# A change to a kernel

A Trainium2 kernel in raw Bass. Each change is traced through the code before it is run; then its result is given, and at the end why.

## The inputs

From the reference program:

~~~python
D_MODEL = 2048
BATCH = 1
SEQ = 256
DEPTH = 1
HEAD_DIM = 128
N_HEAD_SLOTS = 8
DILATED_GROUPS = ((128, 1), (512, 4), (2048, 16))
N_GROUPS = len(DILATED_GROUPS)
ATTN_WIDTH = N_HEAD_SLOTS * HEAD_DIM
POOL_WINDOWS = (2, 4, 8, 16)
N_POOL_GROUPS = len(POOL_WINDOWS)
POOL_WIDTH = D_MODEL // 2
POOL_GROUP = POOL_WIDTH // N_POOL_GROUPS
N_BRANCHES = 2
SPLIT_SIZES = (N_GROUPS * ATTN_WIDTH,
               N_GROUPS * ATTN_WIDTH,
               N_GROUPS * ATTN_WIDTH,
               ATTN_WIDTH,
               POOL_WIDTH,
               POOL_WIDTH,
               N_BRANCHES * D_MODEL)
IN_WIDTH = sum(SPLIT_SIZES)
DEEPNORM_ALPHA = (2.0 * DEPTH) ** 0.25
DEEPNORM_BETA = (8.0 * DEPTH) ** -0.25
LN_EPS = 1e-5
NEG_INF = -1e30
kernel_name = "hybrid_dilated_attn_pool_gated_deepnorm"
_drawn_inputs = setup_inputs
def setup_inputs(seed: int = 0) -> dict:
    key = jax.random.key(seed)
    ks = jax.random.split(key, 11)
    f32 = jnp.float32
    x = jax.random.normal(ks[0], (BATCH, SEQ, D_MODEL), f32)
    w_in = jax.random.normal(ks[1], (DEPTH, D_MODEL, IN_WIDTH), f32) * D_MODEL ** -0.5
    b_gate = jax.random.normal(ks[2], (DEPTH, N_BRANCHES * D_MODEL), f32) * 0.02
    w_pool = jax.random.normal(ks[3], (DEPTH, N_POOL_GROUPS, POOL_GROUP, POOL_GROUP), f32) * POOL_GROUP ** -0.5
    pool_scale = 1.0 + 0.02 * jax.random.normal(ks[4], (DEPTH, POOL_WIDTH), f32)
    w_proj_attn = jax.random.normal(ks[5], (DEPTH, ATTN_WIDTH, D_MODEL), f32) * ATTN_WIDTH ** -0.5 * DEEPNORM_BETA
    w_proj_pool = jax.random.normal(ks[6], (DEPTH, POOL_WIDTH, D_MODEL), f32) * POOL_WIDTH ** -0.5 * DEEPNORM_BETA
    w_out = jax.random.normal(ks[7], (DEPTH, D_MODEL, D_MODEL), f32) * D_MODEL ** -0.5 * DEEPNORM_BETA
    ln_gamma = 1.0 + 0.02 * jax.random.normal(ks[8], (DEPTH, D_MODEL), f32)
    ln_beta = 0.02 * jax.random.normal(ks[9], (DEPTH, D_MODEL), f32)
    return {"x": x, "w_in": w_in, "b_gate": b_gate, "w_pool": w_pool, "pool_scale": pool_scale,
            "w_proj_attn": w_proj_attn, "w_proj_pool": w_proj_pool, "w_out": w_out,
            "ln_gamma": ln_gamma, "ln_beta": ln_beta}
def setup_inputs(seed=0):
    import zlib
    import numpy as np
    out = dict(_drawn_inputs(seed))
    spreads = {}
    factors = {'b_gate': 8.0,
     'pool_scale': 8.0,
     'w_proj_attn': 3.109,
     'ln_gamma': 2.862,
     'ln_beta': 2.783}
    for name, (base, spread) in spreads.items():
        noise = np.random.default_rng([zlib.crc32(name.encode()), seed]).standard_normal(out[name].shape)
        drawn = base * np.exp(spread * noise) if base else spread * noise
        out[name] = __import__('jax').numpy.asarray(drawn.astype(out[name].dtype))
    for name, factor in factors.items():
        out[name] = (out[name] * factor).astype(out[name].dtype)
    return out
~~~

## The kernel

This version passes the check below. Parts that the changes do not touch are left out, as marked.

~~~python
from contextlib import ExitStack
import numpy as np
import concourse.bass as bass
from concourse import mybir
F32 = mybir.dt.float32
F32R = mybir.dt.float32r
ALU = mybir.AluOpType
ACT = mybir.ActivationFunctionType
P = 128
SEQ = 256
D_MODEL = 2048
HEADS = 8
HEAD_DIM = 128
DILATED = ((128, 1), (512, 4), (2048, 16))
GROUPS = len(DILATED)
POOL_WINDOWS = (2, 4, 8, 16)
POOL_GROUP = 256
POOL_WIDTH = D_MODEL // 2
POOL_TILES = POOL_WIDTH // P
POOL_STEPS = 4
POOL_COEFS = POOL_STEPS + 1
LN_EPS = 1e-5
ALPHA = 2.0 ** 0.25
SCALE = HEAD_DIM ** -0.5
NEG_INF = -1e30
TT = SEQ // P
KT = D_MODEL // P
OT = D_MODEL // P
HALF = KT // 2
CHUNK = KT * P
RING = 3
AHEAD = 2
WARM_UP = 8
KEEP_UP = 10
PIECES = tuple((k, k + 2) for k in range(0, KT, 2))
ABREAST = RING
SIDE_BY_SIDE = 5
BY_CHUNK = 3
APART = (ABREAST - 1, ABREAST)
PIECE_COLS = SEQ + ABREAST * P
A_STEPS, A_CHUNKS = HEADS, 12
B_STEPS, B_CHUNKS = 4, 12
A_BANKED = A_CHUNKS - GROUPS
POOL_MAP = A_STEPS * A_CHUNKS
B_FIRST = POOL_MAP + 1
C_FIRST = B_FIRST + B_STEPS * B_CHUNKS
CHUNKS = C_FIRST + OT
BLOCK = 512
ROWS = 5
BLOCKS = D_MODEL // BLOCK
BLOCK_CHUNKS = OT // BLOCKS
BLOCK_KT = KT // BLOCK_CHUNKS
FROM = 1
V_FIRST, Z_ATTN, U_POOL, Z_POOL = 6, 9, 10, 11
SCORES_AFTER, SOFTMAX_SUM, PT_AFTER, PT_SPLIT = 6, 7, 8, 9
assert V_FIRST % RING == 0 and GROUPS == RING
KEYS = SEQ + (GROUPS - 1) * P
PT_BANKS = 2
PAD = 16
LINE = 512
FIRST_TOGETHER, A_TOGETHER, B_TOGETHER = 2, 1, 1
assert all(dilation % TT == 0 for _, dilation in DILATED[1:])
TOKENS = np.arange(SEQ).reshape(P, TT).T.reshape(-1)
def banked(n, j):
    if n == 0:
        return j - min(max(j - V_FIRST, 0), GROUPS)
    return A_STEPS * A_BANKED + n - B_FIRST + j
def banked_per(n):
    return A_BANKED if n == 0 else B_CHUNKS
def layer_kernel(nc, first_d, x_d, stream_d, bias_d, scale_d, gamma_d, rows_d, row_kind_d, ident_d, mask_d,
                 coef_d, inv_d, beta_d, out_d):
    with ExitStack() as ctx:
        def sem(name):
            return ctx.enter_context(nc.semaphore(name))
        def psum(name, shape):
            return ctx.enter_context(nc.psum_tensor(name, shape, F32))
        arena = ctx.enter_context(nc.sbuf_tensor("arena", [P, 206 * 256], F32))
# ... lines 78 to 80 left out
        def place(at, items):
            made = []
            for name, shape, dt in items:
                made.append(nc.alloc_sbuf_tensor_at(name, [P] + shape, dt, offset=at))
                at += 4 * int(np.prod(shape))
            return at, made
# ... lines 87 to 105 left out
        at, (szp, corr, gate_f, th_gate, gate, mixed_f, sum_f) = place(at_szp, [
            ("szp", [POOL_TILES, SEQ], F32), ("corr", [2, SEQ], F32), ("gate_f", [2, SEQ], F32),
            ("th_gate", [2, SEQ], F32), ("gate", [2, SEQ], F32), ("mixed_f", [SEQ], F32),
            ("sum_f", [SEQ], F32)])
        at_phase = at
        end_a, (q_hi, q_lo, keys, v_hi, v_lo, mask, s_sb, pt, mixed_corr, silu_za,
                qk_f, u_pad, pool_a, pool_b, inv) = place(at_phase, [
                    ("q_hi", [GROUPS, SEQ], F32R), ("q_lo", [GROUPS, SEQ], F32R),
                    ("keys", [GROUPS, 2, SEQ], F32R),
                    ("v_hi", [TT, GROUPS * P], F32R),
                    ("v_lo", [TT, GROUPS * P], F32R), ("mask", [TT, KEYS], F32),
# ... lines 117 to 137 left out
        proj_ps = psum("proj_ps", [P, 2, 512])
        attn_ps = psum("attn_ps", [P, 4 * 512])
        value_ps = psum("value_ps", [P, 512])
        mixed_ps = psum("mixed_ps", [P, 512])
        v_ps = (attn_ps[:, 1536:1536 + GROUPS * P], value_ps[:, 0:GROUPS * P])
        proj_pair = attn_ps[:, 0:1024].rearrange("p (b c) -> p b c", b=2)
        def block_sum(c, t):
            return (value_ps, mixed_ps)[t] if c % 2 == 0 else attn_ps[:, (2 + t) * 512:(3 + t) * 512]
        HALF_BLOCK = BLOCK // 2
# ... lines 147 to 160 left out
        lo_split = sem("lo_split")
        chunk_done = sem("chunk_done")
        act_evac = sem("act_evac")
        tanh_done = sem("tanh_done")
        proj_free = sem("proj_free")
# ... lines 166 to 171 left out
        v_hi_done = sem("v_hi_done")
        v_split = sem("v_split")
        pt_ready = sem("pt_ready")
        pt_hi_done = sem("pt_hi_done")
        pt_split = sem("pt_split")
# ... lines 177 to 181 left out
        pool_ready = sem("pool_ready")
        yp_f_ready = sem("yp_f_ready")
        yp_hi_done = sem("yp_hi_done")
        yp_split = sem("yp_split")
# ... lines 186 to 199 left out
        N_CONSTS = 6
        CONSTS = 16 * N_CONSTS
# ... lines 202 to 223 left out
        def apart(j):
            return attn_ps[:, (j - APART[0]) * 512:(j - APART[0] + 1) * 512]
# ... lines 226 to 255 left out
        def _(pe):
            mm, turn = nc.tensor.matmul, nc.tensor.transpose
            ring_hi = w_hi[:, :, :].rearrange("p r c -> p (r c)")
            ring_lo = w_lo[:, :, :].rearrange("p r c -> p (r c)")
            def product(out, a_hi, a_lo, b_hi, b_lo, first=True, last=True):
                mm(out, a_hi, b_hi, start=first, stop=False)
                mm(out, a_hi, b_lo, start=False, stop=False)
                return mm(out, a_lo, b_hi, start=False, stop=last)
# ... lines 264 to 273 left out
            def chunk(n, j, i, per, moving, together=A_TOGETHER):
                slot = (n + j) % RING
                for half in range(2):
                    pe.wait_ge(lo_split, 2 * (n + j) + half + 1 + i * (2 * per))
                    for k in range(half * HALF, (half + 1) * HALF, together):
                        done = k_tiles(slot, range(k, k + together), moving)
                done.then_inc(chunk_done, 1)
            def next_bank(n, j, i):
                pe.wait_ge(proj_free, FROM + banked(n, j) + i * banked_per(n))
            def from_x(bank):
                return lambda k: (proj_ps[:, bank, :], xt[:, k, :, :], k == 0, k == KT - 1)
# ... lines 285 to 298 left out
            def first_chunks():
                for q in range(SIDE_BY_SIDE):
                    for n in range(ABREAST):
                        first_part(n, q)
                for n in range(ABREAST):
                    for q in range(SIDE_BY_SIDE, len(PIECES)):
                        done = first_part(n, q)
                    done.then_inc(chunk_done, 1)
            def scores(i):
                pe.wait_ge(qk_split, i * (2 * GROUPS) + 2 * GROUPS)
                pe.wait_ge(pt_split, FROM + i * PT_BANKS)
                for t in range(TT):
                    q = slice(t * P, (t + 1) * P)
                    out = attn_ps[:, t * 512:(t + 1) * 512].rearrange("p (a c) -> p a c", a=2)
                    for g in range(1, GROUPS):
                        cols = slice((g - 1) * P, g * P)
                        mm(out[:, :, cols], q_hi[:, g, q], keys[:, g, :, q], start=True, stop=False)
                        mm(out[:, 1, cols], q_lo[:, g, q], keys[:, g, 0, q], start=False, stop=True)
                for t in range(TT):
                    q = slice(t * P, (t + 1) * P)
                    done = product(attn_ps[:, 1024 + t * SEQ:1024 + (t + 1) * SEQ], q_hi[:, 0, q], q_lo[:, 0, q],
                                   keys[:, 0, 0, :], keys[:, 0, 1, :])
                done.then_inc(scores_ready, 1)
            def turn_probs(i):
                pe.wait_ge(consts_landed, CONSTS)
                pe.wait_ge(probs_ready, i * 2 + 2)
                for kt in range(TT):
                    for t in range(TT):
                        done = turn(attn_ps[:, kt * SEQ + t * P:kt * SEQ + (t + 1) * P],
                                    s_sb[:, t, kt * P:(kt + 1) * P], ident[:, :])
                done.then_inc(pt_ready, 1)
                for g in range(1, GROUPS):
                    for t in range(TT):
                        done = turn(attn_ps[:, g * SEQ + SEQ + t * P:g * SEQ + SEQ + (t + 1) * P],
                                    s_sb[:, t, (g + 1) * P:(g + 2) * P], ident[:, :])
                done.then_inc(pt_ready, 1)
            def values(j, i):
                n = V_FIRST + j
                pe.wait_ge(lo_split, 2 * n + 2 + i * (2 * A_CHUNKS))
                if j == 0:
                    pe.wait_ge(v_split, FROM + i * TT)
                before, upto = j * KT // GROUPS, (j + 1) * KT // GROUPS
                for k in range(before, upto):
                    cols = slice(k * GROUPS * P, (k + 1) * GROUPS * P)
                    for t in range(TT):
                        tokens = slice(t * P, (t + 1) * P)
                        done = product(v_ps[t][:, :], xt[:, k, 0, tokens], xt[:, k, 1, tokens],
                                       ring_hi[:, cols], ring_lo[:, cols], k == 0, k == KT - 1)
                    if j > 0 and k == before:
                        done.then_inc(chunk_done, 1)
                if j == GROUPS - 1:
                    done.then_inc(chunk_done, 1)
            def mix(i):
                pe.wait_ge(pt_split, FROM + i * PT_BANKS + PT_BANKS)
                pe.wait_ge(v_split, FROM + i * TT + TT)
                pe.wait_ge(mixed_free, FROM + i)
                out = mixed_ps[:, :].rearrange("p (a q) -> p a q", a=2)
                tiles = [(0, 0)] + [(g, kt) for g in range(1, GROUPS) for kt in range(TT)] + [(0, 1)]
                for g, kt in tiles:
                    v = slice(g * P, (g + 1) * P)
                    if g == 0:
                        queries, bank, cols = slice(0, SEQ), 0, slice(kt * SEQ, (kt + 1) * SEQ)
                    else:
                        queries, bank = slice(kt * P, (kt + 1) * P), 1
                        cols = slice((g - 1) * SEQ + kt * P, (g - 1) * SEQ + (kt + 1) * P)
                    mm(out[:, :, queries], v_hi[:, kt, v], pt[:, bank, :, cols],
                       start=(g, kt) == tiles[0], stop=False)
                    done = mm(out[:, 1, queries], v_lo[:, kt, v], pt[:, bank, 0, cols],
                              start=False, stop=(g, kt) == tiles[-1])
                done.then_inc(mixed_ready, 1)
# ... lines 369 to 372 left out
            def pool_map():
                pe.wait_ge(lo_split, 2 * POOL_MAP + 2)
                pe.wait_ge(pool_split, POOL_TILES)
                slot = POOL_MAP % RING
                for g in range(POOL_TILES // 2):
                    for m in range(2):
                        for kk in range(2):
                            cols = slice((g * 2 + kk) * POOL_GROUP + m * P, (g * 2 + kk) * POOL_GROUP + (m + 1) * P)
                            last = product(attn_ps[:, g * 512 + m * SEQ:g * 512 + (m + 1) * SEQ],
                                           w_hi[:, slot, cols], w_lo[:, slot, cols],
                                           p_hi[:, 2 * g + kk, :], p_lo[:, 2 * g + kk, :],
                                           first=(kk == 0), last=(kk == 1))
                    last.then_inc(pool_ready if g < POOL_TILES // 2 - 1 else chunk_done, 1)
            def head(i, first):
                for j in range(A_CHUNKS):
                    if first and j < ABREAST:
                        if j == 0:
                            first_chunks()
                    elif V_FIRST <= j < V_FIRST + GROUPS:
                        values(j - V_FIRST, i)
                    elif first and j in APART:
                        chunk(0, j, i, A_CHUNKS, lambda k: (apart(ABREAST), xt[:, k, :, :], k == 0, k == KT - 1),
                              FIRST_TOGETHER)
                    else:
                        chunk(0, j, i, A_CHUNKS, from_x(j % 2), FIRST_TOGETHER if first and j < V_FIRST else A_TOGETHER)
                    if not (first and j < ABREAST):
                        next_bank(0, j, i)
                    if j == SCORES_AFTER:
                        scores(i)
                    if j == PT_AFTER:
                        turn_probs(i)
            head(0, True)
            mix(0)
            with pe.Fori(1, A_STEPS - 1) as i:
                head(i, False)
                mix(i)
            head(A_STEPS - 1, False)
# ... lines 410 to 470 left out
        def _(act):
# ... lines 472 to 475 left out
            def split_hi(n, j, i, per):
                landed(act, n, j, i, per)
                if n or j >= RING or per:
                    act.wait_ge(chunk_done, FROM + n + j - AHEAD + i * per)
                for half in range(2):
                    hi_part((n + j) % RING, half)
            def correction(n, j, i, per, pair=False, own_bank=False):
                act.wait_ge(chunk_done, FROM + n + j + 1 + i * per)
                if pair:
                    act.wait_ge(proj_free, FROM + banked(n, j) - 2 + i * banked_per(n))
                    activation(corr_pair[:, :, :], proj_pair[:, :, SEQ:2 * SEQ], ACT.Copy).then_inc(act_evac, 1)
                else:
                    b = (n + j) % 2
                    source = (apart(j) if own_bank else proj_ps[:, b, :])[:, SEQ:2 * SEQ]
                    activation(corr[:, b, :], source, ACT.Copy).then_inc(act_evac, 1)
                act.wait_ge(proj_free, FROM + banked(n, j) + i * banked_per(n))
            for q, (before, upto) in enumerate(PIECES):
                act.wait_ge(piece_landed[q], 16)
# ... lines 494 to 499 left out
            def exp_probs(i):
                act.wait_ge(max_ready, i + 1)
                for t in range(TT):
                    activation(s_sb[:, t, :], s_sb[:, t, :], ACT.Exp, bias=nmax[:, t:t + 1], scale=SCALE,
                               accum_out=den[:, t:t + 1]).then_inc(exp_done, 1)
            def v_hi_parts(i):
                act.wait_ge(chunk_done, FROM + V_FIRST + GROUPS + i * A_CHUNKS)
                for t in range(TT):
                    activation(v_hi[:, t, :], v_ps[t][:, :], ACT.Copy).then_inc(v_hi_done, 1)
            def head(i, first):
                for j in range(A_CHUNKS):
                    if j == SOFTMAX_SUM:
                        exp_probs(i)
                    if j == PT_SPLIT:
                        for b in range(PT_BANKS):
                            act.wait_ge(pt_ready, i * PT_BANKS + b + 1)
                            activation(pt[:, b, 0, :], attn_ps[:, b * 512:(b + 1) * 512],
                                       ACT.Copy).then_inc(pt_hi_done, 1)
                    if not first or j > 0:
                        split_hi(0, j + AHEAD, i, A_CHUNKS)
                    if j == V_FIRST + GROUPS - 1:
                        v_hi_parts(i)
                    if j == Z_ATTN:
                        act.wait_ge(proj_free, FROM + banked(0, j) + i * A_BANKED)
                    if not V_FIRST <= j < V_FIRST + GROUPS:
                        correction(0, j, i, A_CHUNKS, own_bank=first and j in APART)
                    if j in (Z_ATTN, Z_POOL):
                        act.wait_ge(proj_free, FROM + banked(0, j) + 1 + i * A_BANKED)
                        z = int(j == Z_POOL)
                        activation(th_gate[:, z, :], gate_f[:, z, :], ACT.Tanh, scale=0.5).then_inc(tanh_done, 1)
            def mix_correction(i):
                act.wait_ge(mixed_ready, i + 1)
                activation(mixed_corr[:, :], mixed_ps[:, SEQ:2 * SEQ], ACT.Copy).then_inc(mixed_corr_done, 1)
            head(0, True)
            mix_correction(0)
            with act.Fori(1, A_STEPS - 1) as i:
                head(i, False)
                mix_correction(i)
            head(A_STEPS - 1, False)
            split_hi(POOL_MAP, AHEAD, 0, 0)
            act.wait_ge(chunk_done, FROM + POOL_MAP + 1)
            act.dma_start(res[:, :, :], x_d).then_inc(tail_landed, 16)
            mix_correction(A_STEPS - 1)
            for g in range(POOL_TILES // 2):
                act.wait_ge(yp_f_ready, g + 1)
                activation(yp[:, 2 * g:2 * g + 2, 0, :],
                           yp_f[:, g % 2, :].rearrange("p (m s) -> p m s", m=2), ACT.Copy).then_inc(yp_hi_done, 1)
            act.wait_ge(bias_ready, 1)
            with act.Fori(0, B_STEPS) as i:
# ... lines 549 to 578 left out
        def _(dve):
# ... lines 580 to 585 left out
                def add(self, ins):
                    ins.then_inc(vec, 1)
                    self.count += 1
                def link(self, ins):
                    self.add(ins)
                    self.ready()
# ... lines 592 to 594 left out
            def lo_part(slot, half):
                cols = slice(half * HALF * P, (half + 1) * HALF * P)
                tt(w_lo[:, slot, cols], w_raw[:, slot, cols], w_hi[:, slot, cols].bitcast(F32),
                   ALU.subtract).then_inc(lo_split, 1)
            def split_lo(n, j, i, per):
                slot = (n + j) % RING
                for half in range(2):
                    dve.wait_ge(hi_split, 2 * (n + j) + half + 1 + i * (2 * per))
                    lo_part(slot, half)
            def halves_summed(dst, n, j, i, own_bank=False):
                dve.wait_ge(act_evac, banked(n, j) + 1 + i * banked_per(n))
                source = (apart(j) if own_bank else proj_ps[:, (n + j) % 2, :])[:, 0:SEQ]
                tt(dst, source, corr[:, (n + j) % 2, :], ALU.add).then_inc(proj_free, 1)
            def freed(n, j, i):
                dve.wait_ge(proj_free, FROM + banked(n, j) + 1 + i * banked_per(n))
            nc.vector.memset(zeros[:, :].bitcast(F32), 0.0).then_inc(zeros_ready, 1)
            for q, (before, upto) in enumerate(PIECES):
# ... lines 612 to 623 left out
            def sigmoid(z, count, i, per):
                dve.wait_ge(tanh_done, count + i * per)
                chain.link(ts(gate[:, z, :], th_gate[:, z, :], 0.5, 0.5, ALU.mult, ALU.add))
# ... lines 627 to 645 left out
            def normalise(i):
                dve.wait_ge(exp_done, i * 2 + 2)
                chain.link(nc.vector.reciprocal(rden[:, 0:2], den[:, 0:2]))
                for t in range(TT):
                    ts(s_sb[:, t, :], s_sb[:, t, :], rden[:, t:t + 1], None, ALU.mult).then_inc(probs_ready, 1)
# ... lines 651 to 666 left out
            def in_halves(row):
                return row.rearrange("p (n a) -> p a n", a=TT)
            def tile_of(t, tile):
                return t[:, bass.ds(tile, 1), :].rearrange("p a s -> p (a s)")
            def split(src, parts, tile, signal):
                both = parts[:, bass.ds(tile, 1), :, :].rearrange("p a b s -> p (a b) s")
                chain.link(copy(both[:, 0, :], src))
                tt(both[:, 1, :], src, both[:, 0, :].bitcast(F32), ALU.subtract).then_inc(signal, 1)
            per_a = 28
            start_a = chain.count
            def head(i, first):
                for j in range(A_CHUNKS):
                    if j == SOFTMAX_SUM:
                        normalise(i)
                    if j == PT_SPLIT:
                        for b in range(PT_BANKS):
                            dve.wait_ge(pt_hi_done, i * PT_BANKS + b + 1)
                            tt(pt[:, b, 1, :], attn_ps[:, b * 512:(b + 1) * 512],
                               pt[:, b, 0, :].bitcast(F32), ALU.subtract).then_inc(pt_split, 1)
                    if j == Z_POOL:
                        freed(0, U_POOL, i)
                        pool(i)
                    if not first or j > 0:
                        split_lo(0, j + AHEAD, i, A_CHUNKS)
                    if j < V_FIRST:
                        g = j // 2
                        hi, lo = ((q_hi[:, g, :], q_lo[:, g, :]), (keys[:, g, 0, :], keys[:, g, 1, :]))[j % 2]
                        halves_summed(qk_f[:, j % 2, :], 0, j, i, own_bank=first and j in APART)
                        freed(0, j, i)
                        chain.link(copy(hi, qk_f[:, j % 2, :]))
                        tt(lo, qk_f[:, j % 2, :], hi.bitcast(F32),
                           ALU.subtract).then_inc(qk_split, 1)
                    if j == SCORES_AFTER:
                        masked_max(i)
                    if j == Z_ATTN:
                        halves_summed(gate_f[:, 0, :], 0, j, i)
                        sigmoid(0, 1, i, 2)
                        chain.add(tt(silu_za[:, :], gate_f[:, 0, :], gate[:, 0, :], ALU.mult))
                    if j == V_FIRST + GROUPS - 1:
                        for t in range(TT):
                            dve.wait_ge(v_hi_done, i * TT + t + 1)
                            tt(v_lo[:, t, :], v_ps[t][:, :], v_hi[:, t, :].bitcast(F32),
                               ALU.subtract).then_inc(v_split, 1)
                    if j == U_POOL:
                        dve.wait_ge(act_evac, banked(0, j) + 1 + i * banked_per(0))
                        main, rest = (row.rearrange("p (a n) -> p a n", a=TT)
                                      for row in (proj_ps[:, j % 2, 0:SEQ], corr[:, j % 2, :]))
                        tt(in_halves(u_pad[:, PAD:PAD + SEQ]), main, rest, ALU.add).then_inc(proj_free, 1)
                    if j == Z_POOL:
                        halves_summed(gate_f[:, 1, :], 0, j, i)
                        sigmoid(1, 2, i, 2)
                        chain.add(stt(out=tile_of(szp, i), in0=gate_f[:, 1, :],
                                      scalar=pool_scale[:, bass.ds(i, 1)], in1=gate[:, 1, :],
                                      op0=ALU.mult, op1=ALU.mult))
            def gated_mix(i):
                dve.wait_ge(mixed_corr_done, i + 1)
                tt(mixed_f[:, :], mixed_ps[:, 0:SEQ], mixed_corr[:, :], ALU.add).then_inc(mixed_free, 1)
                dve.wait_ge(mixed_free, FROM + i + 1)
                chain.link(tt(mixed_f[:, :], mixed_f[:, :], silu_za[:, :], ALU.mult))
                split(mixed_f[:, :], ya, i, y_split)
            head(0, True)
            gated_mix(0)
            assert chain.count - start_a == per_a, chain.count - start_a
            chain.count, chain.per = start_a, per_a
            with dve.Fori(1, A_STEPS - 1) as i:
                chain.i = i
                head(i, False)
                gated_mix(i)
            assert chain.count - start_a == per_a, chain.count - start_a
            chain.count, chain.i = start_a, A_STEPS - 1
            head(A_STEPS - 1, False)
# ... lines 738 to 740 left out
            assert chain.count - start_a == per_a, chain.count - start_a
            chain.count, chain.per = start_a + per_a * A_STEPS, 0
            for g in range(POOL_TILES // 2):
                if g < POOL_TILES // 2 - 1:
                    dve.wait_ge(pool_ready, g + 1)
                else:
                    dve.wait_ge(chunk_done, FROM + POOL_MAP + 1)
                if g >= 2:
                    dve.wait_ge(yp_split, g - 1)
                tt(yp_f[:, g % 2, :], attn_ps[:, g * 512:(g + 1) * 512],
                   szp[:, 2 * g:2 * g + 2, :].rearrange("p a s -> p (a s)"), ALU.mult).then_inc(yp_f_ready, 1)
                if g % 2 == 1:
                    for b in (g - 1, g):
                        dve.wait_ge(yp_hi_done, b + 1)
# ... lines 755 to 894 left out
def _tiles(w):
    k, n = w.shape
    return w.reshape(k // P, P, n // P, P).transpose(2, 1, 0, 3)
def _stream(w_in, w_pool, w_proj_attn, w_proj_pool, w_out):
    cols = _tiles(w_in)
    qkv = GROUPS * HEADS
    z_attn, u_pool, z_pool = 3 * qkv, 3 * qkv + HEADS, 3 * qkv + HEADS + POOL_TILES
    gates = z_pool + POOL_TILES
    stream = np.empty((CHUNKS, P, CHUNK), np.float32)
    n = 0
    for h in range(HEADS):
        order = [part * qkv + g * HEADS + h for g in range(GROUPS) for part in range(2)]
        order += [None] * GROUPS + [z_attn + h, u_pool + h, z_pool + h]
# ... lines 908 to 910 left out
        values = cols[2 * qkv + h:3 * qkv:HEADS].transpose(1, 2, 0, 3).reshape(P, GROUPS, CHUNK)
        stream[n + V_FIRST:n + V_FIRST + GROUPS] = values.transpose(1, 0, 2)
        n += A_CHUNKS
    stream[n] = w_pool.reshape(4, 2, P, POOL_GROUP).transpose(2, 0, 1, 3).reshape(P, CHUNK)
    n += 1
    attn, pool = _tiles(w_proj_attn), _tiles(w_proj_pool)
    last = w_out.reshape(BLOCK_CHUNKS, BLOCK_KT, P, BLOCKS, BLOCK).transpose(3, 0, 2, 1, 4)
    for d in range(OT):
        stream[n] = cols[gates + d].reshape(P, CHUNK)
# ... lines 920 to 928 left out
def kernel(x, w_in, b_gate, w_pool, pool_scale, w_proj_attn, w_proj_pool, w_out, ln_gamma, ln_beta):
# ... lines 930 to 936 left out
    stream = _stream(w_in, w_pool, w_proj_attn, w_proj_pool, w_out)
# ... lines 938 to 954 left out
    args = [nc.dram_tensor(k, v.shape, mybir.dt.from_np(v.dtype), kind="ExternalInput").ap()
            for k, v in arrays.items()]
    args.append(nc.dram_tensor("out_rows", (TT, P, D_MODEL), F32, kind="ExternalOutput").ap())
# ... lines 958 to 963 left out
~~~

## The check

Each version is built for the chip and then run in the instruction-level simulator with its race detector on. The run must end, and the outputs must be finite and agree with the reference within bounds. A version can fail by a data race, a semaphore race, a deadlock, NaN or inf, wrong values, a read of memory that it has not written, or a refusal by the build. The simulator fills memory that was never written with NaN and refuses most reads of bytes that still belong to an earlier tile.

## Change 1, to the kernel above

~~~diff
--- before.py
+++ after.py
@@ -38,10 +38,28 @@
 BY_CHUNK = 3
 APART = (ABREAST - 1, ABREAST)
 PIECE_COLS = SEQ + ABREAST * P
-A_STEPS, A_CHUNKS = HEADS, 12
+A_STEPS = HEADS
 B_STEPS, B_CHUNKS = 4, 12
-A_BANKED = A_CHUNKS - GROUPS
-POOL_MAP = A_STEPS * A_CHUNKS
+QK, V_GROUP, V_CHUNKS, V_TILES = 2 * GROUPS, 4, 4, 6
+A_BANKED = QK + 3
+def groups_by(h):
+    return -(-GROUPS * (h + 1) // V_GROUP)
+def has_values(h):
+    return groups_by(h) > groups_by(h - 1)
+def a_chunks(h):
+    return A_BANKED + V_CHUNKS * has_values(h)
+def z_attn_at(h):
+    return a_chunks(h) - 3
+START = [sum(a_chunks(h) for h in range(before)) for before in range(A_STEPS + 1)]
+POOL_MAP = START[A_STEPS]
+BANKED = [A_BANKED * h + (j if j < QK else max(j - (a_chunks(h) - A_BANKED), QK))
+          for h in range(A_STEPS) for j in range(a_chunks(h))]
+MAP_ORDER = (2, 3, 0, 1)
+def value_runs(group):
+    first = group * V_GROUP % V_TILES
+    fits = min(V_GROUP, V_TILES - first)
+    runs = [(0, first, fits)] + ([(fits, 0, V_GROUP - fits)] if fits < V_GROUP else [])
+    return [tuple(P * tile for tile in run) for run in runs]
 B_FIRST = POOL_MAP + 1
 C_FIRST = B_FIRST + B_STEPS * B_CHUNKS
 CHUNKS = C_FIRST + OT
@@ -51,9 +69,8 @@
 BLOCK_CHUNKS = OT // BLOCKS
 BLOCK_KT = KT // BLOCK_CHUNKS
 FROM = 1
-V_FIRST, Z_ATTN, U_POOL, Z_POOL = 6, 9, 10, 11
 SCORES_AFTER, SOFTMAX_SUM, PT_AFTER, PT_SPLIT = 6, 7, 8, 9
-assert V_FIRST % RING == 0 and GROUPS == RING
+VALUE_PARTS = [TT * sum(len(value_runs(g)) for g in range(before)) for before in range(groups_by(A_STEPS - 1) + 1)]
 KEYS = SEQ + (GROUPS - 1) * P
 PT_BANKS = 2
 PAD = 16
@@ -62,11 +79,13 @@
 assert all(dilation % TT == 0 for _, dilation in DILATED[1:])
 TOKENS = np.arange(SEQ).reshape(P, TT).T.reshape(-1)
 def banked(n, j):
-    if n == 0:
-        return j - min(max(j - V_FIRST, 0), GROUPS)
-    return A_STEPS * A_BANKED + n - B_FIRST + j
+    c = n + j
+    return BANKED[c] if c < POOL_MAP else A_STEPS * A_BANKED + c - B_FIRST
+def bank_of(n, j):
+    c = n + j
+    return BANKED[c] % 2 if c < POOL_MAP else c % 2
 def banked_per(n):
-    return A_BANKED if n == 0 else B_CHUNKS
+    return B_CHUNKS
 def layer_kernel(nc, first_d, x_d, stream_d, bias_d, scale_d, gamma_d, rows_d, row_kind_d, ident_d, mask_d,
                  coef_d, inv_d, beta_d, out_d):
     with ExitStack() as ctx:
@@ -112,8 +131,8 @@
                 qk_f, u_pad, pool_a, pool_b, inv) = place(at_phase, [
                     ("q_hi", [GROUPS, SEQ], F32R), ("q_lo", [GROUPS, SEQ], F32R),
                     ("keys", [GROUPS, 2, SEQ], F32R),
-                    ("v_hi", [TT, GROUPS * P], F32R),
-                    ("v_lo", [TT, GROUPS * P], F32R), ("mask", [TT, KEYS], F32),
+                    ("v_hi", [TT, V_TILES * P], F32R),
+                    ("v_lo", [TT, V_TILES * P], F32R), ("mask", [TT, KEYS], F32),
                     ("s_sb", [TT, KEYS], F32), ("pt", [PT_BANKS, 2, 512], F32R),
                     ("mixed_corr", [SEQ], F32), ("silu_za", [SEQ], F32),
                     ("qk_f", [2, SEQ], F32), ("u_pad", [PAD + SEQ], F32), ("pool_a", [PAD + SEQ], F32),
@@ -139,7 +158,7 @@
         attn_ps = psum("attn_ps", [P, 4 * 512])
         value_ps = psum("value_ps", [P, 512])
         mixed_ps = psum("mixed_ps", [P, 512])
-        v_ps = (attn_ps[:, 1536:1536 + GROUPS * P], value_ps[:, 0:GROUPS * P])
+        v_ps = (attn_ps[:, 1536:1536 + V_GROUP * P], value_ps[:, 0:V_GROUP * P])
         proj_pair = attn_ps[:, 0:1024].rearrange("p (b c) -> p b c", b=2)
         def block_sum(c, t):
             return (value_ps, mixed_ps)[t] if c % 2 == 0 else attn_ps[:, (2 + t) * 512:(3 + t) * 512]
@@ -255,8 +274,6 @@
         @block.tensor
         def _(pe):
             mm, turn = nc.tensor.matmul, nc.tensor.transpose
-            ring_hi = w_hi[:, :, :].rearrange("p r c -> p (r c)")
-            ring_lo = w_lo[:, :, :].rearrange("p r c -> p (r c)")
             def product(out, a_hi, a_lo, b_hi, b_lo, first=True, last=True):
                 mm(out, a_hi, b_hi, start=first, stop=False)
                 mm(out, a_hi, b_lo, start=False, stop=False)
@@ -332,30 +349,28 @@
                         done = turn(attn_ps[:, g * SEQ + SEQ + t * P:g * SEQ + SEQ + (t + 1) * P],
                                     s_sb[:, t, (g + 1) * P:(g + 2) * P], ident[:, :])
                 done.then_inc(pt_ready, 1)
-            def values(j, i):
-                n = V_FIRST + j
-                pe.wait_ge(lo_split, 2 * n + 2 + i * (2 * A_CHUNKS))
-                if j == 0:
-                    pe.wait_ge(v_split, FROM + i * TT)
-                before, upto = j * KT // GROUPS, (j + 1) * KT // GROUPS
-                for k in range(before, upto):
-                    cols = slice(k * GROUPS * P, (k + 1) * GROUPS * P)
+            def values(c, i):
+                group, n = groups_by(i) - 1, START[i] + QK + c
+                if c == 0:
+                    pe.wait_ge(v_split, FROM + VALUE_PARTS[group])
+                for kk in range(BLOCK_KT):
+                    k, cols = c * BLOCK_KT + kk, slice(kk * BLOCK, (kk + 1) * BLOCK)
+                    if kk % 2 == 0:
+                        pe.wait_ge(lo_split, 2 * n + kk // 2 + 1)
                     for t in range(TT):
                         tokens = slice(t * P, (t + 1) * P)
                         done = product(v_ps[t][:, :], xt[:, k, 0, tokens], xt[:, k, 1, tokens],
-                                       ring_hi[:, cols], ring_lo[:, cols], k == 0, k == KT - 1)
-                    if j > 0 and k == before:
-                        done.then_inc(chunk_done, 1)
-                if j == GROUPS - 1:
-                    done.then_inc(chunk_done, 1)
+                                       w_hi[:, n % RING, cols], w_lo[:, n % RING, cols], k == 0, k == KT - 1)
+                done.then_inc(chunk_done, 1)
             def mix(i):
                 pe.wait_ge(pt_split, FROM + i * PT_BANKS + PT_BANKS)
-                pe.wait_ge(v_split, FROM + i * TT + TT)
+                pe.wait_ge(v_split, FROM + VALUE_PARTS[groups_by(i)])
                 pe.wait_ge(mixed_free, FROM + i)
                 out = mixed_ps[:, :].rearrange("p (a q) -> p a q", a=2)
                 tiles = [(0, 0)] + [(g, kt) for g in range(1, GROUPS) for kt in range(TT)] + [(0, 1)]
                 for g, kt in tiles:
-                    v = slice(g * P, (g + 1) * P)
+                    tile = (i * GROUPS + g) % V_TILES
+                    v = slice(tile * P, (tile + 1) * P)
                     if g == 0:
                         queries, bank, cols = slice(0, SEQ), 0, slice(kt * SEQ, (kt + 1) * SEQ)
                     else:
@@ -373,8 +388,11 @@
             def pool_map():
                 pe.wait_ge(lo_split, 2 * POOL_MAP + 2)
                 pe.wait_ge(pool_split, POOL_TILES)
+                pe.wait_ge(v_split, FROM + VALUE_PARTS[-1])
                 slot = POOL_MAP % RING
-                for g in range(POOL_TILES // 2):
+                for g in MAP_ORDER:
+                    if g == 0:
+                        pe.wait_ge(pt_split, FROM + A_STEPS * PT_BANKS)
                     for m in range(2):
                         for kk in range(2):
                             cols = slice((g * 2 + kk) * POOL_GROUP + m * P, (g * 2 + kk) * POOL_GROUP + (m + 1) * P)
@@ -382,31 +400,32 @@
                                            w_hi[:, slot, cols], w_lo[:, slot, cols],
                                            p_hi[:, 2 * g + kk, :], p_lo[:, 2 * g + kk, :],
                                            first=(kk == 0), last=(kk == 1))
-                    last.then_inc(pool_ready if g < POOL_TILES // 2 - 1 else chunk_done, 1)
+                    last.then_inc(pool_ready if g != MAP_ORDER[-1] else chunk_done, 1)
             def head(i, first):
-                for j in range(A_CHUNKS):
+                for j in range(a_chunks(i)):
+                    n = START[i] + j
                     if first and j < ABREAST:
                         if j == 0:
                             first_chunks()
-                    elif V_FIRST <= j < V_FIRST + GROUPS:
-                        values(j - V_FIRST, i)
+                    elif QK <= j < z_attn_at(i):
+                        values(j - QK, i)
                     elif first and j in APART:
-                        chunk(0, j, i, A_CHUNKS, lambda k: (apart(ABREAST), xt[:, k, :, :], k == 0, k == KT - 1),
+                        chunk(n, 0, 0, 0, lambda k: (apart(ABREAST), xt[:, k, :, :], k == 0, k == KT - 1),
                               FIRST_TOGETHER)
                     else:
-                        chunk(0, j, i, A_CHUNKS, from_x(j % 2), FIRST_TOGETHER if first and j < V_FIRST else A_TOGETHER)
+                        chunk(n, 0, 0, 0, from_x(bank_of(n, 0)), FIRST_TOGETHER if first and j < QK else A_TOGETHER)
                     if not (first and j < ABREAST):
-                        next_bank(0, j, i)
+                        next_bank(n, 0, 0)
                     if j == SCORES_AFTER:
                         scores(i)
                     if j == PT_AFTER:
                         turn_probs(i)
-            head(0, True)
-            mix(0)
-            with pe.Fori(1, A_STEPS - 1) as i:
-                head(i, False)
-                mix(i)
-            head(A_STEPS - 1, False)
+                    if j == 0 and i > 0 and not has_values(i - 1):
+                        mix(i - 1)
+            for i in range(A_STEPS):
+                head(i, i == 0)
+                if has_values(i):
+                    mix(i)
             pool_map()
             mix(A_STEPS - 1)
             next_bank(B_FIRST, 0, 0)
@@ -485,8 +504,8 @@
                     act.wait_ge(proj_free, FROM + banked(n, j) - 2 + i * banked_per(n))
                     activation(corr_pair[:, :, :], proj_pair[:, :, SEQ:2 * SEQ], ACT.Copy).then_inc(act_evac, 1)
                 else:
-                    b = (n + j) % 2
-                    source = (apart(j) if own_bank else proj_ps[:, b, :])[:, SEQ:2 * SEQ]
+                    b = bank_of(n, j)
+                    source = (apart(n + j) if own_bank else proj_ps[:, b, :])[:, SEQ:2 * SEQ]
                     activation(corr[:, b, :], source, ACT.Copy).then_inc(act_evac, 1)
                 act.wait_ge(proj_free, FROM + banked(n, j) + i * banked_per(n))
             for q, (before, upto) in enumerate(PIECES):
@@ -503,45 +522,51 @@
                     activation(s_sb[:, t, :], s_sb[:, t, :], ACT.Exp, bias=nmax[:, t:t + 1], scale=SCALE,
                                accum_out=den[:, t:t + 1]).then_inc(exp_done, 1)
             def v_hi_parts(i):
-                act.wait_ge(chunk_done, FROM + V_FIRST + GROUPS + i * A_CHUNKS)
+                act.wait_ge(chunk_done, FROM + START[i] + z_attn_at(i))
                 for t in range(TT):
-                    activation(v_hi[:, t, :], v_ps[t][:, :], ACT.Copy).then_inc(v_hi_done, 1)
+                    for source, dst, width in value_runs(groups_by(i) - 1):
+                        activation(v_hi[:, t, dst:dst + width], v_ps[t][:, source:source + width],
+                                   ACT.Copy).then_inc(v_hi_done, 1)
+            def pt_hi_parts(i):
+                for b in range(PT_BANKS):
+                    act.wait_ge(pt_ready, i * PT_BANKS + b + 1)
+                    activation(pt[:, b, 0, :], attn_ps[:, b * 512:(b + 1) * 512],
+                               ACT.Copy).then_inc(pt_hi_done, 1)
             def head(i, first):
-                for j in range(A_CHUNKS):
+                for j in range(a_chunks(i)):
+                    n = START[i] + j
                     if j == SOFTMAX_SUM:
                         exp_probs(i)
                     if j == PT_SPLIT:
-                        for b in range(PT_BANKS):
-                            act.wait_ge(pt_ready, i * PT_BANKS + b + 1)
-                            activation(pt[:, b, 0, :], attn_ps[:, b * 512:(b + 1) * 512],
-                                       ACT.Copy).then_inc(pt_hi_done, 1)
+                        pt_hi_parts(i)
+                    if j == 0 and i > 0 and not has_values(i - 1):
+                        pt_hi_parts(i - 1)
                     if not first or j > 0:
-                        split_hi(0, j + AHEAD, i, A_CHUNKS)
-                    if j == V_FIRST + GROUPS - 1:
+                        split_hi(n, AHEAD, 0, 0)
+                    if j == z_attn_at(i) - 1 and has_values(i):
                         v_hi_parts(i)
-                    if j == Z_ATTN:
-                        act.wait_ge(proj_free, FROM + banked(0, j) + i * A_BANKED)
-                    if not V_FIRST <= j < V_FIRST + GROUPS:
-                        correction(0, j, i, A_CHUNKS, own_bank=first and j in APART)
-                    if j in (Z_ATTN, Z_POOL):
-                        act.wait_ge(proj_free, FROM + banked(0, j) + 1 + i * A_BANKED)
-                        z = int(j == Z_POOL)
+                    if not QK <= j < z_attn_at(i):
+                        correction(n, 0, 0, 0, own_bank=first and j in APART)
+                    if j in (z_attn_at(i), z_attn_at(i) + 2):
+                        act.wait_ge(proj_free, FROM + banked(n, 0) + 1)
+                        z = int(j > z_attn_at(i))
                         activation(th_gate[:, z, :], gate_f[:, z, :], ACT.Tanh, scale=0.5).then_inc(tanh_done, 1)
+                    if j == 0 and i > 0 and not has_values(i - 1):
+                        mix_correction(i - 1)
             def mix_correction(i):
                 act.wait_ge(mixed_ready, i + 1)
                 activation(mixed_corr[:, :], mixed_ps[:, SEQ:2 * SEQ], ACT.Copy).then_inc(mixed_corr_done, 1)
-            head(0, True)
-            mix_correction(0)
-            with act.Fori(1, A_STEPS - 1) as i:
-                head(i, False)
-                mix_correction(i)
-            head(A_STEPS - 1, False)
+            for i in range(A_STEPS):
+                head(i, i == 0)
+                if has_values(i):
+                    mix_correction(i)
+            pt_hi_parts(A_STEPS - 1)
             split_hi(POOL_MAP, AHEAD, 0, 0)
             act.wait_ge(chunk_done, FROM + POOL_MAP + 1)
             act.dma_start(res[:, :, :], x_d).then_inc(tail_landed, 16)
             mix_correction(A_STEPS - 1)
-            for g in range(POOL_TILES // 2):
-                act.wait_ge(yp_f_ready, g + 1)
+            for n, g in enumerate(MAP_ORDER):
+                act.wait_ge(yp_f_ready, n + 1)
                 activation(yp[:, 2 * g:2 * g + 2, 0, :],
                            yp_f[:, g % 2, :].rearrange("p (m s) -> p m s", m=2), ACT.Copy).then_inc(yp_hi_done, 1)
             act.wait_ge(bias_ready, 1)
@@ -603,8 +628,8 @@
                     lo_part(slot, half)
             def halves_summed(dst, n, j, i, own_bank=False):
                 dve.wait_ge(act_evac, banked(n, j) + 1 + i * banked_per(n))
-                source = (apart(j) if own_bank else proj_ps[:, (n + j) % 2, :])[:, 0:SEQ]
-                tt(dst, source, corr[:, (n + j) % 2, :], ALU.add).then_inc(proj_free, 1)
+                source = (apart(n + j) if own_bank else proj_ps[:, bank_of(n, j), :])[:, 0:SEQ]
+                tt(dst, source, corr[:, bank_of(n, j), :], ALU.add).then_inc(proj_free, 1)
             def freed(n, j, i):
                 dve.wait_ge(proj_free, FROM + banked(n, j) + 1 + i * banked_per(n))
             nc.vector.memset(zeros[:, :].bitcast(F32), 0.0).then_inc(zeros_ready, 1)
@@ -672,86 +697,89 @@
                 both = parts[:, bass.ds(tile, 1), :, :].rearrange("p a b s -> p (a b) s")
                 chain.link(copy(both[:, 0, :], src))
                 tt(both[:, 1, :], src, both[:, 0, :].bitcast(F32), ALU.subtract).then_inc(signal, 1)
-            per_a = 28
-            start_a = chain.count
+            def pt_lo_parts(i):
+                for b in range(PT_BANKS):
+                    dve.wait_ge(pt_hi_done, i * PT_BANKS + b + 1)
+                    tt(pt[:, b, 1, :], attn_ps[:, b * 512:(b + 1) * 512],
+                       pt[:, b, 0, :].bitcast(F32), ALU.subtract).then_inc(pt_split, 1)
+            def v_lo_parts(i):
+                group = groups_by(i) - 1
+                runs = value_runs(group)
+                for t in range(TT):
+                    dve.wait_ge(v_hi_done, VALUE_PARTS[group] + (t + 1) * len(runs))
+                    for source, dst, width in runs:
+                        tt(v_lo[:, t, dst:dst + width], v_ps[t][:, source:source + width],
+                           v_hi[:, t, dst:dst + width].bitcast(F32), ALU.subtract).then_inc(v_split, 1)
             def head(i, first):
-                for j in range(A_CHUNKS):
+                z_attn = z_attn_at(i)
+                for j in range(a_chunks(i)):
+                    n = START[i] + j
                     if j == SOFTMAX_SUM:
                         normalise(i)
                     if j == PT_SPLIT:
-                        for b in range(PT_BANKS):
-                            dve.wait_ge(pt_hi_done, i * PT_BANKS + b + 1)
-                            tt(pt[:, b, 1, :], attn_ps[:, b * 512:(b + 1) * 512],
-                               pt[:, b, 0, :].bitcast(F32), ALU.subtract).then_inc(pt_split, 1)
-                    if j == Z_POOL:
-                        freed(0, U_POOL, i)
+                        pt_lo_parts(i)
+                    if j == 0 and i > 0 and not has_values(i - 1):
+                        pt_lo_parts(i - 1)
+                    if j == z_attn + 2:
+                        freed(n - 1, 0, 0)
                         pool(i)
                     if not first or j > 0:
-                        split_lo(0, j + AHEAD, i, A_CHUNKS)
-                    if j < V_FIRST:
+                        split_lo(n, AHEAD, 0, 0)
+                    if j < QK:
                         g = j // 2
                         hi, lo = ((q_hi[:, g, :], q_lo[:, g, :]), (keys[:, g, 0, :], keys[:, g, 1, :]))[j % 2]
-                        halves_summed(qk_f[:, j % 2, :], 0, j, i, own_bank=first and j in APART)
-                        freed(0, j, i)
+                        halves_summed(qk_f[:, j % 2, :], n, 0, 0, own_bank=first and j in APART)
+                        freed(n, 0, 0)
                         chain.link(copy(hi, qk_f[:, j % 2, :]))
                         tt(lo, qk_f[:, j % 2, :], hi.bitcast(F32),
                            ALU.subtract).then_inc(qk_split, 1)
+                    if j == z_attn:
+                        halves_summed(gate_f[:, 0, :], n, 0, 0)
+                        sigmoid(0, 1, i, 2)
+                        chain.add(tt(silu_za[:, :], gate_f[:, 0, :], gate[:, 0, :], ALU.mult))
                     if j == SCORES_AFTER:
                         masked_max(i)
-                    if j == Z_ATTN:
-                        halves_summed(gate_f[:, 0, :], 0, j, i)
-                        sigmoid(0, 1, i, 2)
-                        chain.add(tt(silu_za[:, :], gate_f[:, 0, :], gate[:, 0, :], ALU.mult))
-                    if j == V_FIRST + GROUPS - 1:
-                        for t in range(TT):
-                            dve.wait_ge(v_hi_done, i * TT + t + 1)
-                            tt(v_lo[:, t, :], v_ps[t][:, :], v_hi[:, t, :].bitcast(F32),
-                               ALU.subtract).then_inc(v_split, 1)
-                    if j == U_POOL:
-                        dve.wait_ge(act_evac, banked(0, j) + 1 + i * banked_per(0))
+                    if j == z_attn - 1 and has_values(i):
+                        v_lo_parts(i)
+                    if j == z_attn + 1:
+                        dve.wait_ge(act_evac, banked(n, 0) + 1)
                         main, rest = (row.rearrange("p (a n) -> p a n", a=TT)
-                                      for row in (proj_ps[:, j % 2, 0:SEQ], corr[:, j % 2, :]))
+                                      for row in (proj_ps[:, bank_of(n, 0), 0:SEQ], corr[:, bank_of(n, 0), :]))
                         tt(in_halves(u_pad[:, PAD:PAD + SEQ]), main, rest, ALU.add).then_inc(proj_free, 1)
-                    if j == Z_POOL:
-                        halves_summed(gate_f[:, 1, :], 0, j, i)
+                    if j == z_attn + 2:
+                        halves_summed(gate_f[:, 1, :], n, 0, 0)
                         sigmoid(1, 2, i, 2)
                         chain.add(stt(out=tile_of(szp, i), in0=gate_f[:, 1, :],
                                       scalar=pool_scale[:, bass.ds(i, 1)], in1=gate[:, 1, :],
                                       op0=ALU.mult, op1=ALU.mult))
+                    if j == 0 and i > 0 and not has_values(i - 1):
+                        gated_mix(i - 1)
             def gated_mix(i):
                 dve.wait_ge(mixed_corr_done, i + 1)
                 tt(mixed_f[:, :], mixed_ps[:, 0:SEQ], mixed_corr[:, :], ALU.add).then_inc(mixed_free, 1)
                 dve.wait_ge(mixed_free, FROM + i + 1)
                 chain.link(tt(mixed_f[:, :], mixed_f[:, :], silu_za[:, :], ALU.mult))
                 split(mixed_f[:, :], ya, i, y_split)
-            head(0, True)
-            gated_mix(0)
-            assert chain.count - start_a == per_a, chain.count - start_a
-            chain.count, chain.per = start_a, per_a
-            with dve.Fori(1, A_STEPS - 1) as i:
-                chain.i = i
-                head(i, False)
-                gated_mix(i)
-            assert chain.count - start_a == per_a, chain.count - start_a
-            chain.count, chain.i = start_a, A_STEPS - 1
-            head(A_STEPS - 1, False)
+            for i in range(A_STEPS):
+                head(i, i == 0)
+                if has_values(i):
+                    gated_mix(i)
+            pt_lo_parts(A_STEPS - 1)
             split_lo(POOL_MAP, AHEAD, 0, 0)
             ts(half_bias[:, :], gate_bias[:, :], 0.5, None, ALU.mult).then_inc(bias_ready, 1)
             gated_mix(A_STEPS - 1)
-            assert chain.count - start_a == per_a, chain.count - start_a
-            chain.count, chain.per = start_a + per_a * A_STEPS, 0
-            for g in range(POOL_TILES // 2):
-                if g < POOL_TILES // 2 - 1:
-                    dve.wait_ge(pool_ready, g + 1)
+            for n, g in enumerate(MAP_ORDER):
+                if n < len(MAP_ORDER) - 1:
+                    dve.wait_ge(pool_ready, n + 1)
                 else:
                     dve.wait_ge(chunk_done, FROM + POOL_MAP + 1)
-                if g >= 2:
-                    dve.wait_ge(yp_split, g - 1)
+                if n >= 2:
+                    dve.wait_ge(yp_split, n - 1)
                 tt(yp_f[:, g % 2, :], attn_ps[:, g * 512:(g + 1) * 512],
                    szp[:, 2 * g:2 * g + 2, :].rearrange("p a s -> p (a s)"), ALU.mult).then_inc(yp_f_ready, 1)
-                if g % 2 == 1:
-                    for b in (g - 1, g):
-                        dve.wait_ge(yp_hi_done, b + 1)
+                if n % 2 == 1:
+                    for before, b in ((n - 1, MAP_ORDER[n - 1]), (n, g)):
+                        dve.wait_ge(yp_hi_done, before + 1)
                         tt(yp[:, 2 * b:2 * b + 2, 1, :], yp_f[:, b % 2, :].rearrange("p (m s) -> p m s", m=2),
                            yp[:, 2 * b:2 * b + 2, 0, :].bitcast(F32), ALU.subtract).then_inc(yp_split, 1)
             per_b = 4 * 5
@@ -904,13 +932,16 @@
     n = 0
     for h in range(HEADS):
         order = [part * qkv + g * HEADS + h for g in range(GROUPS) for part in range(2)]
-        order += [None] * GROUPS + [z_attn + h, u_pool + h, z_pool + h]
+        order += [None] * (a_chunks(h) - A_BANKED) + [z_attn + h, u_pool + h, z_pool + h]
         for j, tile in enumerate(order):
             if tile is not None:
                 stream[n + j] = cols[tile].reshape(P, CHUNK)
-        values = cols[2 * qkv + h:3 * qkv:HEADS].transpose(1, 2, 0, 3).reshape(P, GROUPS, CHUNK)
-        stream[n + V_FIRST:n + V_FIRST + GROUPS] = values.transpose(1, 0, 2)
-        n += A_CHUNKS
+        if has_values(h):
+            group = range(V_GROUP * (groups_by(h) - 1), V_GROUP * groups_by(h))
+            values = cols[[2 * qkv + tile % GROUPS * HEADS + tile // GROUPS for tile in group]]
+            values = values.transpose(1, 2, 0, 3).reshape(P, V_CHUNKS, CHUNK)
+            stream[n + QK:n + QK + V_CHUNKS] = values.transpose(1, 0, 2)
+        n += a_chunks(h)
     stream[n] = w_pool.reshape(4, 2, P, POOL_GROUP).transpose(2, 0, 1, 3).reshape(P, CHUNK)
     n += 1
     attn, pool = _tiles(w_proj_attn), _tiles(w_proj_pool)
~~~

### Trace

1. Hunks in order.
 - Constants: `A_CHUNKS` becomes `a_chunks(h)`, and `START`, `BANKED`, `MAP_ORDER`, `value_runs` are added.
 - `VALUE_PARTS` replaces `V_FIRST` and the other position names.
 - `banked`, `bank_of`, `banked_per`: PSUM bank and `proj_free` counting.
 - `v_hi`, `v_lo` grow from 384 to 768 columns per token tile.
 - `v_ps` becomes 512 wide in `attn_ps` bank 3 and `value_ps`.
 - PE: `values`, `mix`, `pool_map` and `head`, with the loop unrolled.
 - ACT: `correction`, `v_hi_parts`, `pt_hi_parts`, `head`, and the pool tail order.
 - DVE: `halves_summed`, `pt_lo_parts`, `v_lo_parts`, `head`, the chain counts and the pool tail.
 - `_stream`: value chunks of four tiles.

2. Counts. `groups_by` for h = 0..7 is 1, 2, 3, 3, 4, 5, 6, 6, so `has_values` fails only for 3 and 7. Chunks per head are 13, 13, 13, 9, 13, 13, 13, 9. `START` is 0, 13, 26, 39, 48, 61, 74, 87, 96. `POOL_MAP` is 96, equal to the old 8 * 12, so the stream keeps its length and ring phase.

3. Does the stream layout match `values`? `cols[[...]]` has shape (4, P, 16, 128). After the transpose and reshape, chunk c holds k = 4c..4c+3, each with 4 * 128 = 512 columns. `values` takes `k = c * BLOCK_KT + kk` with `BLOCK_KT` 4 and columns `kk * BLOCK`, which agrees. Tile index 3h + g maps to `2 * qkv + g * HEADS + h`, the old column tile. A half chunk is 1024 columns, so kk 0, 1 need half 0 and kk 2, 3 half 1, matching `2 * n + kk // 2 + 1`. Each product writes 512 fp32, exactly one bank, which the Trainium skill's PSUM page allows.

4. Ring. `split_hi(n, AHEAD, 0, 0)` prepares chunk n+2 in slot (n+2)%3, last used by chunk n-1, and waits `chunk_done >= 1 + n`, that is chunks 0..n-1. First trip n = 1 prepares chunk 3; n = 12 gives 14, n = 13 gives 15; the last, n = 95, gives 97. The call after the loop gives 98. Each value chunk increments `chunk_done` once, so the count holds. `landed` is not printed, but the old `split_hi(POOL_MAP, AHEAD, 0, 0)` used it in this form.

5. Are v tiles overwritten while needed? The groups start at slots 0, 4, 2, 0, 4, 2, with 1, 2, 1, 1, 2, 1 runs. `VALUE_PARTS` is 0, 2, 6, 8, 10, 14, 16. Head 1's group writes tiles 4..7 to slots 4, 5, 0, 1, replacing tiles 0, 1 read by mix(0). Head 2's group writes 8..11 over 2..5, last read by mix(1). Head 4's group writes 12..15 over 6..9, and tile 9 belongs to head 3. mix(3) stands after chunk 48 on PE, before `values` of head 4. ACT writes only after `chunk_done` reaches `FROM + 48 + 10`, and the tensor-engine page states that matmuls complete in program order, so mix(3) has read. DVE follows through `v_hi_done`. Head 5 replaces 10..13 after mix(4); head 6 replaces 14..17 after mix(5).

6. Is a tile read before it is written? mix(1) needs tiles 3, 4, 5: tile 3 from group 0 and 4, 5 from group 1. It waits `FROM + VALUE_PARTS[2]` = 7, all six DVE parts plus the initial one. mix(3) needs 9..11 and waits 9; mix(7) needs 21..23 and waits 17. Every wait covers its group.

7. v PSUM. `values` at c = 0 waits `v_split` for all earlier parts, so both readers of bank 3 and `value_ps` have finished. DVE waits `VALUE_PARTS[group] + (t + 1) * len(runs)`: for group 1, t = 0, that is 4, both ACT runs of t = 0. DVE reads bank 3 only once ACT has moved to `value_ps`, so the bank-collision warning is met.

8. Projection banks. Head 0 uses `BANKED` 0..5, then 6 at each value chunk and at j = 10, then 7 and 8; head 1 starts at 9 in bank 1. Parity now alternates over the whole A phase. Head 3's z_attn has index 33, bank 1; the preceding `next_bank` waits `proj_free >= FROM + 32`, which frees index 31, the previous user of bank 1. The removed ACT wait at `Z_ATTN` covered equal `corr` banks for j = 5 and j = 9; now z_attn uses the other half from j = 5, and j = 5's correction ends by waiting that j = 4 is freed. Chunk 95 (index 71) and chunk 97 share bank 1, but PE waits `next_bank(B_FIRST, 0, 0)` = FROM + 72, and ACT waits `banked(n, 0) + 1` before the last tanh. That corner closes too.

9. Could the short heads deadlock? In head 3, j = 6 is z_attn and also where the scores go. PE runs chunk 45, then scores. ACT corrects and waits for DVE's sum before tanh. DVE sums, takes tanh, then `masked_max`. Placing z_attn before `masked_max` keeps ACT's tanh independent of the scores. At j = 7 `exp_probs(3)` and `normalise(3)` run; PE turns after j = 8. Chunk 47's lo parts come from iteration j = 6, so PE reaches the turns.

10. Delayed work in head 4. ACT takes `pt_hi_parts(3)`, splits chunk 50, corrects chunk 48, then runs `mix_correction(3)`. DVE takes `pt_lo_parts(3)`, `split_lo`, the sum, then `gated_mix(3)`. PE does chunk 48, whose lo parts were made at n = 46, then mix(3), which needs only earlier work plus `pt_split` 9. No cycle results. `silu_za` of head 3 is read there before head 4 writes it. scores(4) waits `pt_split >= 9`, so banks 0 and 1 are drained.

11. Pool tail. Order 2, 3, 0, 1. Bank 2's scores were read before `probs_ready`, which PE awaited in `turn_probs(7)`. Bank 3 is covered by `v_split` 17; banks 0, 1 by `pt_split` 17, from `pt_lo_parts(7)` ahead of `gated_mix(7)`. ACT runs `pt_hi_parts(7)` before it waits on pool_map's `chunk_done`, so that wait can be met. `pool_ready` gets three increments and the last goes to `chunk_done`; DVE reads bank g in the same order. `yp_f` alternates 0, 1, 0, 1 with `yp_split >= n - 1`. Which `yp_split` values the B products await is not printed.

12. Chain. With the loop in Python, the running count replaces `start_a + per_a * i`, and head(0) already ran under the initial settings. The class body is partly unseen.

13. Space. `v_hi` and `v_lo` add 3072 bytes each per partition. Lines 87 to 105 and 117 to 137 hold the remaining placements, so the total and the overlays cannot be formed. Whether unprinted lines use a removed name cannot be checked either.

14. Weighing. No printed wait falls short, and the slot, bank and count arithmetic agrees for heads 0, 3, 4 and 7. The riskiest new access is ACT writing slot 3 (tile 15 over tile 9) after the delayed mix(3), closed by `act.wait_ge(chunk_done, FROM + START[i] + z_attn_at(i))`. The remaining doubt is the 6 KiB of growth and the unseen lines. The forecast is a pass.

Verdict before the run: it passes the check (chance of passing: 83 in 100).

### Result

The version passed the check. It also gave the right result on a Trainium2 chip.

## Why change 1 passed

A near version failed with a data race:

~~~text
PsumBankConflict: PSUM bank conflict (core 0): DVE READ(attn_ps) and the earlier Activation READ(attn_ps) both use PSUM bank 5, partitions 0-31, and nothing orders them: the earlier instruction is Activation instruction #97 and engine DVE is only synchronized with Activation instructions through #96.
Prior Instruction I-5026 : ACT Activation out=[dt.float32r@v_hi_81_set:[[1536, 128], [1, 256]]] in=[dt.float32@attn_ps_set+1792:[[2048, 128], [1, 256]], 0, 1, 0] func=ActivationFunctionType.Copy  update:S[v_hi_done]++1
[cut]
~~~

From that version to this one:

~~~diff
--- before.py
+++ after.py
@@ -705,9 +705,8 @@
             def v_lo_parts(i):
                 group = groups_by(i) - 1
-                done = VALUE_PARTS[group]
+                runs = value_runs(group)
                 for t in range(TT):
-                    for source, dst, width in value_runs(group):
-                        done += 1
-                        dve.wait_ge(v_hi_done, done)
+                    dve.wait_ge(v_hi_done, VALUE_PARTS[group] + (t + 1) * len(runs))
+                    for source, dst, width in runs:
                         tt(v_lo[:, t, dst:dst + width], v_ps[t][:, source:source + width],
                            v_hi[:, t, dst:dst + width].bitcast(F32), ALU.subtract).then_inc(v_split, 1)
~~~

The place most open to breakage is a value group that wraps round the tile ring. `value_runs` then returns two runs, and ACT reads one PSUM bank twice, through `v_ps[t][:, source:source + width]`. For group 1 the runs take source columns 0–255 and 256–511 of the same bank. DVE must not read that bank between them.

The line that keeps this right is `dve.wait_ge(v_hi_done, VALUE_PARTS[group] + (t + 1) * len(runs))`. For group 1 and t = 0 it waits for 2 + 2 = 4, so both ACT copies have ended before either subtract starts.

The near version waited run by run, for 3 and then 4. After 3, DVE's first subtract could read bank columns 0–255 while ACT copied the rest. The message shows this: the earlier ACT instruction reads `attn_ps_set+1792`, which is 1536 + 256, so it is the second run at t = 0. DVE was synchronised only through #96, and the conflict is with #97. The columns are disjoint, but the bank is the same.

The deciding rule is in the Trainium skill's PSUM page: two engines must not use one bank and quadrant at once, reads against reads included. The message applies it. The chip run passed as well; no chip run of the near version is shown.

The trace in hindsight. The forecast was right. Step 7 decided it: it recounted the wait as 4, "both ACT runs of t = 0", and tied that to the bank-collision warning. Step 14 named another access, the delayed overwrite of slot 3, as the riskiest, while the near version broke at step 7's wait.



Step 11's claim that bank 2's scores were read rests on `masked_max`, which is left out; step 4 leaned on the unprinted `landed`, and step 12 on the partly unseen chain class. The pass settles the doubts of step 13, space and removed names, and of step 11's `yp_split` readers for this version.

To carry over. When one PSUM bank's evacuation is cut into several instructions on two engines, check that the second engine waits for every read the first makes of that bank, not only for the columns it needs itself.
